# A change to a kernel

A Trainium2 kernel in raw Bass. Each change is traced through the code before it is run; then its result is given, and at the end why.

## The inputs

From the reference program:

~~~python
D_MODEL = 1024
BATCH = 1
SEQ = 512
DEPTH = 2
N_A = DEPTH // 2
N_B = DEPTH - N_A
HEAD_DIM = 64
N_HEADS = D_MODEL // HEAD_DIM
N_META = 16
BLOCK = 128
PAD = BLOCK - N_META
D_DECAY_LORA = max(32, int(round(1.8 * D_MODEL ** 0.5 / 32)) * 32)
D_AAA_LORA = max(32, int(round(1.8 * D_MODEL ** 0.5 / 32)) * 32)
D_MV_LORA = max(32, int(round(1.3 * D_MODEL ** 0.5 / 32)) * 32)
D_GATE_LORA = max(32, int(round(0.6 * D_MODEL ** 0.8 / 32)) * 32)
D_FF = int(math.ceil(8 * D_MODEL / 3 / 256)) * 256
CONV_WIDTH = 3
GN_EPS = 64e-5
RMS_EPS = 1e-6
GRID_W = 64
CTX_LEN = 256
N_MIXERS = 4
WINDOW = 128
WIN_HEADS = 16
WIN_KV = 4
WIN_HD = 64
AX_HEADS = 8
AX_KV = 2
AX_HD = 128
ML_HEADS = 4
ML_DK = 128
ML_DV = 256
ML_CHUNK = 128
D_FF_2 = 2816
ROPE_THETA = 10000.0
EPS = 1e-6
NEG = -1e30
_drawn_inputs = setup_inputs
def setup_inputs(seed=0):
    out = dict(first_inputs(seed))
    for name, value in second_inputs(seed + 1).items():
        if name != "x":
            out[name + "_2"] = value
    return out
def setup_inputs(seed=0):
    import zlib
    import numpy as np
    out = dict(_drawn_inputs(seed))
    spreads = {}
    factors = {'norm_ffn_g': 2.715,
     'ffn_conv_b': 5.246,
     'rw_w1': 8.0,
     'rw_w2': 8.0,
     'rw_lnx_g': 4.271,
     'rw_lnx_b': 7.541,
     'kv_norm_g': 4.759,
     'ctx_2': 2.683,
     'win_q_norm_2': 8.0,
     'win_k_norm_2': 8.0,
     'win_sink_2': 8.0}
    for name, (base, spread) in spreads.items():
        noise = np.random.default_rng([zlib.crc32(name.encode()), seed]).standard_normal(out[name].shape)
        drawn = base * np.exp(spread * noise) if base else spread * noise
        out[name] = jnp.asarray(drawn.astype(out[name].dtype))
    for name, factor in factors.items():
        out[name] = (out[name] * factor).astype(out[name].dtype)
    return out
~~~

## The kernel

This version passes the check below. Parts that the changes do not touch are left out, as marked.

~~~python
from contextlib import ExitStack
import numpy as np
import concourse.bass as bass
from concourse import mybir
F32 = mybir.dt.float32
F32R = mybir.dt.float32r
ALU = mybir.AluOpType
ACT = mybir.ActivationFunctionType
AX = mybir.AxisListType
D = 1024
L = 528
NM = 16
LX = 512
# ... lines 14 to 31 left out
CST = {}
# ... lines 33 to 46 left out
NCSB = 512
# ... lines 48 to 95 left out
    def mat(tag, kt, pairs, rows=128, cols=256):
# ... lines 97 to 103 left out
        for half in range(2):
# ... lines 105 to 133 left out
PLAN = weight_plan()
# ... lines 135 to 142 left out
    def at(self, *key):
        return self.sem, self.count[key]
    def up(self, *key):
        assert self.order[self.made] == key, (self.order[self.made], key)
        self.made += 1
        return self.sem, 1
class Arena:
    def __init__(self, nc, base, size):
        self.nc, self.lo, self.hi = nc, base, base + size
    def left(self, name, shape, dt=F32):
        n = -(-4 * int(np.prod(shape[1:])) // 32) * 32
        at, self.lo = self.lo, self.lo + n
        assert self.lo <= self.hi, (name, self.lo - self.hi)
        return self.nc.alloc_sbuf_tensor_at(name, shape, dt, offset=at)
    def right(self, name, shape, dt=F32):
        n = -(-4 * int(np.prod(shape[1:])) // 32) * 32
        self.hi -= n
        assert self.lo <= self.hi, (name, self.lo - self.hi)
        return self.nc.alloc_sbuf_tensor_at(name, shape, dt, offset=self.hi)
def splits(ntok):
    return [(0, ntok)] if ntok <= 512 else [(0, ntok // 2), (ntok // 2, ntok // 2)]
def flat(ap, ntok):
    return ap.rearrange("p (a b) -> p a b", a=len(splits(ntok)))
# ... lines 166 to 178 left out
def chunks_of(tag, j):
    return [(n, p[2], p[3]) for n, p in enumerate(PLAN) if p[0] == tag and p[1] == j]
def program(nc, d_h, d_ctx, d_vec, d_cst, d_csr, d_csb, d_csw, d_w, d_ada, d_cond, d_out):
    with ExitStack() as ctx:
        def sem(name):
            return ctx.enter_context(nc.semaphore(name))
        def sig(name, order):
            return Sig(sem(name), order)
        def more(before, order):
            return Sig(before.sem, order, before.total)
        psum = ctx.enter_context(nc.psum_tensor("psum", [128, 8, 512], F32))
        slab = ctx.enter_context(nc.sbuf_tensor("slab", [128, SLAB // 4], F32))
        mem = Arena(nc, -(-nc.sbuf_base // 32) * 32 - SLAB, SLAB)
# ... lines 192 to 194 left out
        ones = cst[:, CST["ones"]:CST["ones"] + 128]
        bones = cst[:, CST["bones"]:CST["bones"] + 128]
        bo2 = cst[:, CST["bo2"]:CST["bo2"] + 2]
        eps6 = cst[:, CST["eps"]:CST["eps"] + 1]
        epsg = cst[:, CST["eps"] + 1:CST["eps"] + 2]
        def v(name, i=0, n=1):
            o = VEC[name] + i
            return vec[:, o:o + n]
# ... lines 203 to 209 stand in the diff
        w_lo = sig("w_lo", [(n,) for n in range(NCH)])
        w_used = sig("w_used", [(n,) for n in range(NCH)])
        def w_dma(e, n):
            _, _, _, kt, rows, cols = PLAN[n]
            if n >= NR:
                e.wait_ge(*w_lo.at(n - NR))
            e.dma_start(wraw[0:rows, n % NR, 0:kt * cols], d_w[n, 0:rows, 0:kt * cols]).then_inc(w_in[n % NR], 16)
        def w_split_act(e, n):
            if n >= NCH:
                return
            _, _, _, kt, rows, cols = PLAN[n]
            e.wait_ge(w_in[n % NR], 16 * (n // NR + 1))
            if n >= NH:
                e.wait_ge(*w_used.at(n - NH))
            e.copy(whi[0:rows, n % NH, 0:kt * cols], wraw[0:rows, n % NR, 0:kt * cols]).then_inc(*w_hi.up(n))
        def w_split_dve(e, n):
            if n >= NCH:
                return
            _, _, _, kt, rows, cols = PLAN[n]
            e.wait_ge(*w_hi.at(n))
            e.tensor_tensor(wlo[0:rows, n % NH, 0:kt * cols], wraw[0:rows, n % NR, 0:kt * cols],
                            whi[0:rows, n % NH, 0:kt * cols].bitcast(F32), ALU.subtract).then_inc(*w_lo.up(n))
        def w_view(n):
            _, _, _, kt, rows, cols = PLAN[n]
            f = lambda t: t[0:rows, n % NH, 0:kt * cols].rearrange("p (k c) -> p k c", k=kt)
            return f(whi), f(wlo), cols
        def last_chunk(tag, j):
            return chunks_of(tag, j)[-1][0]
        def splits_ahead(e, split, tag, j):
            for n, _, _ in chunks_of(tag, j):
                split(e, n + NH - 1)
        class Pair:
            def __init__(self, put, name, kt, ntok, rows=128):
                self.hi = put(name + "h", [rows, kt, ntok], F32R)
                self.lo = put(name + "l", [rows, kt, ntok], F32R)
        def lin_pe(e, tag, x, pairs, ntok, need, room, kt=8, bpp=2, set0=0, t0=0, after=None):
            sl = splits(ntok)
            for j in range(pairs):
                b0 = lin_bank(ntok, bpp, set0 + j)
                room(e, j)
                for n, k0, cnt in chunks_of(tag, j):
# ... lines 251 to 270 left out
        def lin_psum(ntok, bpp, j, nb, bw=128):
# ... lines 272 to 274 left out
        def lin_tok_pe(e, tag, x, quads, ntok, need, room, t0=0):
            tiles = [(o, min(128, ntok - o)) for o in range(0, ntok, 128)]
            for j in range(quads):
                for n, k0, cnt in chunks_of(tag, j):
# ... lines 279 to 334 left out
        RMS = ["r0", "f0", "sb", "f1", "fin", "cx", "l0", "f2", "sc", "f3"]
# ... lines 336 to 339 left out
        def rms_act(e, t, src, ntok, sq, rt, bank, there):
            ring = sq.shape[1]
            for k in range(8):
# ... lines 343 to 345 left out
                e.activation(sq[:, k % ring, :], src(k), ACT.Square).then_inc(*n_sq.up(t, k))
            e.wait_ge(*n_ss.at(t, 7))
            for h in range(2):
                e.activation(rt[:, h * ntok // 2:(h + 1) * ntok // 2], rms_psum(ntok, bank, h), ACT.Sqrt, bias=eps6,
                             scale=1.0 / D).then_inc(*n_rt.up(t, h))
        def rms_psum(ntok, bank, h):
            half = ntok // 2
            return psum[:, bank + h, 0:half] if ntok > 512 else psum[:, bank, h * half:(h + 1) * half]
        def rms_pe(e, t, ntok, sq, bank):
            ring = sq.shape[1]
            for k in range(8):
                e.wait_ge(*n_sq.at(t, k))
                for si, (o, ln) in enumerate(splits(ntok)):
                    ins = e.matmul(psum[:, bank + si, 0:ln], ones, sq[:, k % ring, o:o + ln], start=k == 0, stop=k == 7)
# ... lines 360 to 365 left out
        NORMS = ["f0", "f1", "cx", "l0", "f2", "sc", "f3"]
# ... lines 367 to 373 left out
        def norm_dve(e, t, src, ntok, rt, gain, bias, tmp, x, cols, ready):
            e.wait_ge(*n_rc.at(t, 1))
            ready(e)
            for k in range(8):
# ... lines 378 to 380 left out
                e.scalar_tensor_tensor(out=tk, in0=src(k), scalar=gain(k), in1=rt[:, :], op0=ALU.mult,
# ... lines 382 to 390 left out
        def norm_act(e, t, bias, tmp, x, cols):
            for k in range(8):
                e.wait_ge(*n_t.at(t, k))
                if bias is None:
                    e.copy(x.hi[:, k, cols], tmp[:, k % 3, :]).then_inc(*n_hi.up(t, k))
                else:
                    e.activation(x.hi[:, k, cols], tmp[:, k % 3, :], ACT.Identity, bias=bias(k)).then_inc(*n_hi.up(t, k))
        def norm_pool(e, t, tmp, x, cols):
            for k in range(8):
                if k % 3:
# ... lines 401 to 407 stand in the diff
        def add_dve(e, t, tag, h_, ntok, gate=None, set0=0):
            for j in range(4):
                splits_ahead(e, w_split_dve, tag, j)
                for p in range(2):
                    nb = 2 * j + p
                    hv, ps = flat(h_[:, nb, :], ntok), lin_psum(ntok, 2, set0 + j, p)
                    e.wait_ge(*w_used.at(last_chunk(tag, j)))
                    if gate is None:
                        e.tensor_tensor(hv, ps, hv, ALU.add).then_inc(*res.up(t, nb))
                    else:
                        e.scalar_tensor_tensor(out=hv, in0=ps, scalar=gate(nb), in1=hv, op0=ALU.mult,
                                               op1=ALU.add).then_inc(*res.up(t, nb))
        top0 = mem.hi
        vtok = mem.left("vtok", [128, 5, D])
# ... lines 422 to 425 left out
        twa = Pair(mem.right, "twa", 1, L)
# ... lines 427 to 431 left out
        mem.lo = s1b
# ... lines 433 to 436 left out
        mem.lo = st1
# ... lines 438 to 449 left out
        LORA = [("w1", 0, 64, ACT.Tanh), ("a1", 0, 64, ACT.Copy), ("g1a", 0, 128, ACT.Sigmoid), ("g1b", 1, 32, ACT.Sigmoid)]
# ... lines 451 to 473 left out
        def mix_act(e, i, used):
            g = 8 * MIX.index(i)
            for k in range(8):
# ... lines 477 to 479 left out
                e.copy(xs.hi[:, k, :], xt[:, (g + k) % 3, :]).then_inc(*m_hi.up(i, k))
# ... lines 481 to 486 left out
        def lora_act(e, t):
            _, k, rows, func = next(x for x in LORA if x[0] == t)
# ... lines 489 to 494 left out
            e.activation(flat(lt[0:rows, :], L), lin_psum(L, 1, 0, 0, rows), func).then_inc(*l_t.up(t))
            e.wait_ge(*l_t.at(t))
            e.copy(out.hi[o:o + rows, k, :], lt[0:rows, :]).then_inc(*l_hi.up(t))
        def lora_dve(e, t):
            _, k, rows, _ = next(x for x in LORA if x[0] == t)
# ... lines 500 to 512 left out
        def keep_act(e, tag, dst, out):
            for j in range(4):
                splits_ahead(e, w_split_act, tag, j)
                e.wait_ge(*w_used.at(last_chunk(tag, j)))
                for p in range(2):
                    e.activation(flat(dst(2 * j + p), L), lin_psum(L, 2, j, p), ACT.Copy).then_inc(*out.up(2 * j + p))
# ... lines 519 to 540 left out
        def proj_act(e):
# ... lines 542 to 551 left out
            for j in range(4):
                splits_ahead(e, w_split_act, "wv", j)
                e.wait_ge(*w_used.at(last_chunk("wv", j)))
                for ti in range(5):
                    n, q = min(128, L - 128 * ti), 5 * j + ti
                    e.activation(vtok[0:n, ti, 256 * j:256 * j + 256], psum[0:n, q % 8, 0:256],
                                 ACT.Copy).then_inc(*v_out.up(q))
# ... lines 559 to 561 left out
        def proj_dve(e):
# ... lines 563 to 569 left out
            e.wait_ge(*zeroed.at("h", 0))
# ... lines 571 to 588 left out
        def proj_pool(e):
            e.memset(hn[:, :, 0:1], 0.0).then_inc(*zeroed.up("h", 0))
            e.wait_ge(*zeroed.at("h", 0))
# ... lines 592 to 612 left out
        mem.lo = st2
        mem.hi = top0
# ... lines 615 to 650 left out
        def prep_pe(e):
# ... lines 652 to 661 left out
            for k, i, s in PT:
                if s == 2:
# ... lines 664 to 666 left out
                    for ti in range(5):
                        n, c0 = min(128, L - 128 * ti), 32 * ti + 2 * k
                        ins = e.matmul(psum[0:n, 0, c0:c0 + 2], KA[:, i, 128 * ti:128 * ti + n], bo2, start=True, stop=True,
                                       skip_group_check=True)
                    ins.then_inc(*p_bon.up(k))
        def prep_act(e):
# ... lines 673 to 679 left out
            e.copy(tw2.hi[:, 0, :], twa.hi[64:128, 0, :].bitcast(F32)).then_inc(*p_tw.up(0))
            e.copy(tw2.lo[:, 0, :], twa.lo[64:128, 0, :].bitcast(F32)).then_inc(*p_tw.up(1))
            for nb in range(8):
# ... lines 683 to 685 left out
                e.activation(flat(BT[:, nb, :], L), psum[:, 2 * (nb % 4):2 * (nb % 4) + 2, 0:264], ACT.Sigmoid,
                             bias=v("a0", nb)).then_inc(*p_a.up(nb))
# ... lines 688 to 777 left out
        NLN = 4
# ... lines 779 to 785 left out
        ZP = mem.left("ZP", [128, NLN, 4, 128])
# ... lines 787 to 805 left out
        at = lambda *names: [(blk, c) for _, blk, c, s in SCAN if s in names]
# ... lines 807 to 852 left out
        def scan_pe(e):
            for ln, blk, c, s in SCAN:
# ... lines 855 to 895 left out
                elif s[0] == "X":
# ... lines 897 to 899 left out
                    for j in range(2):
                        if s[1] < q.NL - 1:
                            e.matmul(pv[:, j, 0:T], q.X[0:T, 2 + j, 0:T], q.W[0:T, j, 0:T], start=f, stop=False,
                                     skip_group_check=True)
                            f = False
                        ins = e.matmul(pv[:, 2 + j, 0:T], q.W[0:T, j, 0:T], q.X[0:T, 2 + j, 0:T], start=f, stop=True,
                                       skip_group_check=True)
# ... lines 907 to 947 left out
        def scan_act(e):
# ... lines 949 to 951 left out
            for ln, blk, c, s in SCAN:
# ... lines 953 to 983 left out
                elif s == "s3":
                    e.wait_ge(*c_s3.at(blk, c))
                    e.activation(q.U[0:T, :], p1[:, 0:128], ACT.Copy).then_inc(*c_u.up(blk, c))
                elif s == "y":
                    e.wait_ge(*c_y.at(blk, c))
                    e.activation(RA[:, 1, blk, q.tok], psum[:, q.b0, 0:T], ACT.Copy).then_inc(*c_ye.up(blk, c))
        def scan_dve(e):
            e.wait_ge(*p_r.at(7))
            for ln, blk, c, s in SCAN:
                q, T, prev = Lane(ln, blk, c), (128 if c < 4 else 16), before(blk, c)
                p0, p1 = psum[0:T, q.b0, :], psum[0:T, q.b1, :]
                if s == "tr":
# ... lines 996 to 1000 left out
                    e.wait_ge(*zeroed.at("ZP", 0))
# ... lines 1002 to 1031 left out
        def scan_pool(e):
            e.wait_ge(*p_sb.at(4))
            e.memset(ZP[:, :, :, :], 0.0).then_inc(*zeroed.up("ZP", 0))
            for ln, blk, c, s in SCAN:
                q, T, prev = Lane(ln, blk, c), (128 if c < 4 else 16), before(blk, c)
                if s == "tr":
# ... lines 1038 to 1041 left out
                    else:
                        e.wait_ge(*zeroed.at("ZP", 0))
# ... lines 1044 to 1052 left out
        mem.lo = st2 - 128 - 5120
# ... lines 1054 to 1106 left out
        def gate_act(e):
            splits_ahead(e, w_split_act, "g2a", 0)
            for k in range(8):
# ... lines 1110 to 1116 left out
                e.copy(xo1.hi[:, k, :], yc[:, i, :]).then_inc(*o_hi.up(k))
# ... lines 1118 to 1120 left out
        def gate_dve(e):
            e.wait_ge(*c_ye.at(*c_ye.order[-1]))
            for ti in range(5):
                n = min(128, L - 128 * ti)
                vv = vtok[0:n, ti, :].rearrange("p (h x) -> p h x", h=16)
                e.tensor_tensor(vv, vv, sbt[0:n, ti, :].unsqueeze(2).broadcast_to((n, 16, 64)),
                                ALU.mult).then_inc(*o_bon.up(ti))
# ... lines 1128 to 1185 left out
        def ffn_pe(e, F, start):
# ... lines 1187 to 1189 left out
            for half in range(2):
# ... lines 1191 to 1193 left out
                lin_pe(e, (f, "up", half), F.x, 11, ntok, lambda e, k: half or e.wait_ge(*norm_lo(f, k)),
                       lambda e, j: room(e, j, 15 * half), set0=15 * half)
                lin_pe(e, (f, "dn", half), F.hid, 4, ntok, lambda e, k: e.wait_ge(*f_lo.at(f, 11 * half + k)),
                       lambda e, j: room(e, j, 15 * half + 11), kt=11, set0=15 * half + 11)
        def ffn_act(e, F, there, bias):
# ... lines 1199 to 1203 left out
            for half in range(2):
                for j in range(11):
# ... lines 1206 to 1208 left out
                    for val in range(2):
# ... lines 1210 to 1212 left out
                        e.activation(flat(F.U[:, c % 4, lead:lead + ntok], ntok), lin_psum(ntok, 2, 15 * half + j, val),
                                     ACT.Copy).then_inc(*f_u.up(f, c))
# ... lines 1215 to 1218 left out
                    if half and j == 0:
                        e.wait_ge(*w_used.at(last_chunk((f, "dn", 0), 3)))
                    e.copy(F.hid.hi[:, j, :], g).then_inc(*f_hi.up(f, p))
                for j in range(4):
                    splits_ahead(e, w_split_act, (f, "dn", half), j)
        def ffn_dve(e, F, gain, bias, cw, cb, gate, ready):
            f, ntok = F.f, F.ntok
            rms_dve(e, f, ntok, F.rt)
            norm_dve(e, f, lambda k: F.h[:, k, :], ntok, F.rt, gain, bias, F.nt, F.x, slice(0, ntok), ready)
            e.wait_ge(*zeroed.at(f, 0 if cb else 1))
            for half in range(2):
                for j in range(11):
                    p = 11 * half + j
                    splits_ahead(e, w_split_dve, (f, "up", half), j)
# ... lines 1233 to 1247 left out
                tag = (f, "dn", half)
                for j in range(4):
# ... lines 1250 to 1252 left out
                    for q in range(2):
                        nb = 2 * j + q
                        hv, ps = flat(F.h[:, nb, :], ntok), lin_psum(ntok, 2, 15 * half + 11 + j, q)
                        e.wait_ge(*w_used.at(last_chunk(tag, j)))
                        if gate is None:
                            e.tensor_tensor(hv, ps, hv, ALU.add).then_inc(*res.up(f + "ab"[half], nb))
                        else:
                            e.scalar_tensor_tensor(out=hv, in0=ps, scalar=gate(nb), in1=hv, op0=ALU.mult,
                                                   op1=ALU.add).then_inc(*res.up(f + "ab"[half], nb))
        def ffn_pool(e, F, causal):
            f, ntok = F.f, F.ntok
            if causal:
                norm_pool(e, f, F.nt, F.x, slice(0, ntok))
            e.wait_ge(*n_lov.at(f, 6 if causal else 7))
            e.wait_ge(*norm_lo(f, 7))
            e.memset(F.U[:, :, 0:F.lead], 0.0).then_inc(*zeroed.up(f, 0))
            if not causal:
                e.memset(F.U[:, :, ntok + 1:ntok + 2], 0.0).then_inc(*zeroed.up(f, 1))
# ... lines 1271 to 1274 left out
                e.tensor_tensor(g, g, u, ALU.mult).then_inc(*f_g.up(f, p))
                e.wait_ge(*f_hi.at(f, p))
                e.tensor_tensor(F.hid.lo[:, p % 11, :], g, F.hid.hi[:, p % 11, :].bitcast(F32), ALU.subtract).then_inc(*f_lo.up(f, p))
        mem.lo = st1 - (20480 + 8448 + 33792 + 16896)
        F0 = Ffn("f0", hres, L, True, 0)
# ... lines 1280 to 1295 stand in the diff
        b_t = more(m_xt, [(i, k) for i in range(2) for k in range(8)])
        b_hi = more(m_hi, [(i, k) for i in range(2) for k in range(8)])
        b_lo = more(m_lop, [(i, k) for i in range(2) for k in range(8)])
# ... lines 1299 to 1304 stand in the diff
            rms_pe(e, "sb", L, sqs, 0)
            def room(out):
                def f(e, j):
                    if j >= 2:
                        e.wait_ge(*out.at(4 * (j - 2) + 3))
                return f
            lin_pe(e, "sbq", xq, 4, L, lambda e, k: e.wait_ge(*b_lo.at(0, k)), room(b_ql))
            e.wait_ge(*b_ql.at(15))
            lin_pe(e, "sbk", xq, 4, L, lambda e, k: e.wait_ge(*b_lo.at(1, k)), room(b_kl))
            e.wait_ge(*b_kl.at(15))
            def room_v(e, q):
                if q >= 8:
                    e.wait_ge(*b_v.at(q - 8))
            lin_tok_pe(e, "sbv", xq, 4, L, lambda e, k: None, room_v)
        def sbp_act(e):
            rms_act(e, "sb", lambda k: hres[:, k, :], L, sqs, rts, 0, lambda e, k: e.wait_ge(*res.at("f0b", k)))
            for i, tag in enumerate(("sbq", "sbk")):
                for k in range(8):
# ... lines 1323 to 1325 left out
                    e.copy(xq.hi[:, k, :], nts[:, k % 2, :]).then_inc(*b_hi.up(i, k))
                for j in range(4):
                    splits_ahead(e, w_split_act, tag, j)
                    e.wait_ge(*w_used.at(last_chunk(tag, j)))
                    for hh in range(4 * j, 4 * j + 4):
                        r, ps = slice(64 * (hh % 2), 64 * (hh % 2) + 64), lin_psum(L, 2, j, hh // 2 % 2)
                        if i == 0:
                            for d in range(2):
                                e.activation(flat(Qa[64 * d:64 * d + 64, hh, :], L), ps[r], ACT.Copy,
                                             scale=0.125).then_inc(*b_q.up(hh, d))
                        else:
                            e.activation(flat(Ks[r, hh * L:hh * L + L], L), ps[r], ACT.Copy).then_inc(*b_k.up(hh))
            for j in range(4):
# ... lines 1339 to 1348 stand in the diff
            rms_dve(e, "sb", L, rts)
            e.wait_ge(*n_rc.at("sb", 1))
            for i, tag in enumerate(("sbq", "sbk")):
                for k in range(8):
                    if 8 * i + k >= 2:
                        e.wait_ge(*b_lo.at((8 * i + k - 2) // 8, (8 * i + k - 2) % 8))
                    e.scalar_tensor_tensor(out=nts[:, k % 2, :], in0=hres[:, k, :], scalar=v("kvn" if i else "nmix1", k),
                                           in1=rts[:, :], op0=ALU.mult, op1=ALU.mult).then_inc(*b_t.up(i, k))
                for j in range(4):
                    splits_ahead(e, w_split_dve, tag, j)
                    for hh in range(4 * j, 4 * j + 4):
                        r, o = slice(64 * (hh % 2), 64 * (hh % 2) + 64), slice(64 - 64 * (hh % 2), 128 - 64 * (hh % 2))
# ... lines 1361 to 1367 stand in the diff
                            e.wait_ge(*b_k.at(hh))
                            e.tensor_tensor(flat(Ks[o, hh * L:hh * L + L], L), ps[r],
                                            flat(Ks[r, hh * L:hh * L + L], L).bitcast(F32), ALU.subtract).then_inc(*b_kl.up(hh))
            for j in range(4):
                splits_ahead(e, w_split_dve, "sbv", j)
        def sbp_pool(e):
            for i in range(2):
                for k in range(8):
# ... lines 1376 to 1395 stand in the diff
        units = [(hh, q) for hh in range(16) for q in range(3)]
        NU = len(units)
        place, _at = [], 0
        for _, _q in units:
# ... lines 1400 to 1405 left out
        d_cb = sem("d_cb")
        s_cst = sig("s_cst", [(0,), (1,)])
# ... lines 1408 to 1411 left out
        s_m = sig("s_m", [(u, kb) for u in range(NU) for kb in kbs[units[u][1]]])
        s_h = sig("s_h", uu())
        s_l = sig("s_l", uu())
        s_c = sig("s_c", uu())
        s_w = sig("s_w", uu())
        s_pv = sig("s_pv", uu())
        s_oh = more(o_hi, [(b,) for b in range(8)])
# ... lines 1419 to 1434 stand in the diff
                    b0, s2_ = place[u], hh % 2
                    e.wait_ge(*s_l.at(u))
                    if u == 0:
                        e.wait_ge(*s_cst.at(1))
                    for (kb, a, n, bk, col) in ps_:
                        first, bank = 128 * kb, b0 + bk
                        so = offs[kb] + a - first
                        for sv in (sph, spl):
                            ins = e.matmul(psum[:, bank, col:col + n], ntri, sv[:, s2_, so:so + n], start=False, stop=False,
                                           skip_group_check=True)
                        for later in range(kb + 1, 5):
# ... lines 1446 to 1449 left out
                            src = offs[later] + lo_ - 128 * later
                            for sv in (sph, spl):
                                ins = e.matmul(psum[:, bank, col + lo_ - a:col + n], nones, sv[:, s2_, src:src + m],
                                               start=False, stop=False, skip_group_check=True)
                        if a == first:
                            m = min(128, n)
                            ins = e.matmul(psum[:, bank, col:col + m], identR[:, :], negm[:, 0:m], start=False, stop=False,
                                           skip_group_check=True)
                    ins.then_inc(*s_c.up(u))
# ... lines 1459 to 1496 stand in the diff
                    w = u + 2
                    hh, q, ps_, nb, n, so, zv, mv, hv, _ = unit(w)
                    e.wait_ge(*s_m.at(w, kbs[q][-1]))
                    if hh >= 2:
                        e.wait_ge(*s_c.at(3 * (hh - 2) + 2))
                    e.copy(hv, zv).then_inc(*s_h.up(w))
                if 0 <= u < NU:
                    hh, q, ps_, nb, n, so, _, _, _, _ = unit(u)
                    wv = wtt[:, u % 2, 0:nb * n].rearrange("p (a b) -> p a b", a=nb)
# ... lines 1506 to 1509 left out
                if 0 <= u + 3 < NU:
                    w = u + 3
                    hh, q, ps_, nb, n, so, zv, mv, _, _ = unit(w)
# ... lines 1513 to 1516 left out
                if 0 <= u - 1 < NU:
                    hh, q = units[u - 1]
                    if q == 2 and hh % 2:
                        e.wait_ge(*s_pv.at(u - 1))
                        e.copy(flat(XoT.hi[:, hh // 2, :], L), psum[:, 6:8, 0:264]).then_inc(*s_oh.up(hh // 2))
        def sba_dve(e):
            for u in range(-4, NU + 1):
                if 0 <= u + 1 < NU:
                    w = u + 1
                    hh, q, ps_, nb, n, so, zv, mv, hv, lv_ = unit(w)
                    e.wait_ge(*s_h.at(w))
                    e.tensor_tensor(lv_, zv, hv.bitcast(F32), ALU.subtract).then_inc(*s_l.up(w))
                if 0 <= u + 2 < NU:
                    w = u + 2
                    hh, q, ps_, nb, n, so, zv, mv, hv, lv_ = unit(w)
                    e.wait_ge(*s_ln.at(w, 1))
                    e.scalar_tensor_tensor(out=zv, in0=mv, scalar=-0.5, in1=zv, op0=ALU.mult, op1=ALU.add).then_inc(*s_sp.up(w))
                if 0 <= u + 3 < NU:
                    w = u + 3
                    hh, q, ps_, nb, n, so, zv, mv, hv, lv_ = unit(w)
# ... lines 1537 to 1541 left out
                    elif w == 0:
                        e.wait_ge(*b_v.at(19))
                    e.tensor_scalar(f(mv), pv, 0.0, -2.0, ALU.max, ALU.mult).then_inc(*s_ax.up(w, 0))
                    e.wait_ge(*s_ax.at(w, 0))
                    e.tensor_tensor(f(zv), pv, f(mv), ALU.add).then_inc(*s_ax.up(w, 1))
                if 0 <= u - 1 < NU:
                    hh, q = units[u - 1]
                    if q == 2 and hh % 2:
                        e.wait_ge(*s_oh.at(hh // 2))
# ... lines 1551 to 1557 stand in the diff
                for kb in kbs[q]:
                    m, o = min(128, L - 128 * kb), offs[kb] - so
                    e.tensor_tensor(zv[:, o:o + m], zv[:, o:o + m], mlt[:, 0:m], ALU.mult).then_inc(*s_m.up(u, kb))
        mem.hi = top0
        hres1 = mem.right("hres1", [128, 8, L])
        assert mem.hi == top1
        mem.lo = sb0
        F1 = Ffn("f1", hres1, L, True, 1)
        def sbo_pe(e):
            e.wait_ge(*s_ol.at(7))
            def room(e, j):
                if j >= 2:
                    e.wait_ge(*res.at("sbo", 2 * (j - 2) + 1))
            lin_pe(e, "sbo", XoT, 4, L, lambda e, k: None, room)
        def sbo_act(e):
            for j in range(4):
                splits_ahead(e, w_split_act, "sbo", j)
        def sbo_dve(e):
            e.wait_ge(d_sp, 32)
            add_dve(e, "sbo", "sbo", hres1, L)
        x2 = hres1[:, :, NM:L]
        mem.lo = sb0
        finsq = mem.left("finsq", [128, 2, L])
        finrt = mem.left("finrt", [128, L])
        mem.lo = sb0
        qw = mem.right("qw", [128, 8, LX])
        kw = mem.right("kw", [128, 2, LX + LC])
        vw = mem.left("vw", [128, 6, 4, 128])
# ... lines 1586 to 1594 left out
        mem.lo = wx0
# ... lines 1596 to 1602 left out
        mem.lo = rp0
        mem.hi = top1
# ... lines 1605 to 1608 left out
        q_k = more(b_v, [(nb,) for nb in range(2)])
        q_v = more(q_k, [(ti,) for ti in range(6)])
# ... lines 1611 to 1660 left out
        def win_act(e):
# ... lines 1662 to 1668 left out
            for nb in range(2):
                e.activation(kw[:, nb, :].rearrange("p (a b) -> p a b", a=2), lin_psum(LX + LC, 2, 1, nb),
                             ACT.Copy).then_inc(*q_k.up(nb))
            splits_ahead(e, w_split_act, "winv", 0)
            e.wait_ge(*w_used.at(last_chunk("winv", 0)))
            e.wait_ge(*zeroed.at("vw", 0))
            for ti in range(6):
                e.activation(vw[:, ti, :, 0:64], psum[:, ti, 0:256].rearrange("p (h x) -> p h x", h=4),
                             ACT.Copy).then_inc(*q_v.up(ti))
            for j in range(4):
                splits_ahead(e, w_split_act, "winq", j)
                e.wait_ge(*w_used.at(last_chunk("winq", j)))
                for p in range(2):
                    e.activation(flat(qw[:, 2 * j + p, :], LX), lin_psum(LX, 2, j, p), ACT.Copy).then_inc(*q_q.up(2 * j + p))
            e.preload_act_table_set("natural_log_exp_and_others")
            for n, i, s in RT:
# ... lines 1685 to 1695 left out
                elif s == 4:
                    e.wait_ge(*r_c.at(n, 1))
                    for p in range(2):
                        r = slice(64 * p, 64 * p + 64)
                        if n < 2:
                            for d in range(p + 1):
                                e.copy(Kw[64 * d:64 * d + 64, 2 * n + p, :], ap[r]).then_inc(*r_h.up(n, p, d))
                        else:
                            for d in range(2):
                                e.copy(Qaw[64 * d:64 * d + 64, 2 * (n - 2) + p, :], ap[r]).then_inc(*r_h.up(n, p, d))
        def win_dve(e):
# ... lines 1707 to 1717 left out
            norm_dve(e, "cx", lambda k: ctxt[:, k, :], LC, cxrt, lambda k: gc[:, k:k + 1], lambda k: ada[:, 0, k, 1:2], ncnt, xa,
                     slice(LX, LX + LC), lambda e: e.wait_ge(*g_n.at("gc")))
            norm_dve(e, "l0", lambda k: x2[:, k, :], LX, l0rt, lambda k: gl[:, k:k + 1], lambda k: ada[:, 0, k, 0:1], nlnt, xa,
                     slice(0, LX), lambda e: e.wait_ge(*fin_n.at(7)))
# ... lines 1722 to 1749 left out
        def win_pool(e):
            e.wait_ge(*fin_n.at(7))
            e.memset(vw[:, :, :, 64:128], 1.0).then_inc(*zeroed.up("vw", 0))
# ... lines 1753 to 1764 left out
        zo = mem.left("zo", [128, 128])
# ... lines 1766 to 1774 left out
        on = mem.left("on", [128, 2, 2, 128])
# ... lines 1776 to 1818 left out
        def watt_pe(e):
            e.wait_ge(*r_l.at(9, 1))
            e.wait_ge(*r_s.at(9))
            for s, g, q in WATT:
# ... lines 1823 to 1825 left out
                if s == "max":
# ... lines 1827 to 1833 left out
                    if k1 - k0 > 256:
                        e.matmul(flatp[:, c0 + 512:c0 + 640], lhs, Kw[:, kv, k0 + 256:k1], start=True, stop=False,
                                 skip_group_check=True)
# ... lines 1837 to 1843 left out
                elif s == "key":
# ... lines 1845 to 1856 left out
                    e.matmul(ob, oR[:, :], dg[:, i, :, :], start=False, stop=True, skip_group_check=True).then_inc(*t_k.up(g, q))
                elif s == "val":
# ... lines 1859 to 1862 left out
                    ins = e.matmul(psum[:, b, :], vw[:, ts_[q][0], kv, :], Pw[:, n % NP, :], start=q == 0, stop=False,
                                   skip_group_check=True)
                    if q == NQ[g] - 1:
                        e.wait_ge(*t_de.at(g, 3))
                        if g == 0:
                            e.wait_ge(*zeroed.at("zo", 1))
# ... lines 1869 to 1875 left out
        def watt_act(e):
            e.wait_ge(*r_c.at(9, 1))
            e.copy(mk[:, :], csw[:, 0:256]).then_inc(*t_c.up(0))
            e.copy(oR[:, :], ones).then_inc(*t_c.up(1))
            e.copy(iR[:, :], ident).then_inc(*t_c.up(2))
            for s, g, q in WATT:
# ... lines 1882 to 1896 left out
                elif s == "end" and q == 3:
                    cs_ = slice(128 * qb, 128 * qb + 128)
                    e.wait_ge(*t_o.at(g, 1))
                    e.copy(XoW.hi[:, 2 * kv:2 * kv + 2, cs_], on[:, i, :, :]).then_inc(*t_oh.up(g))
# ... lines 1901 to 1945 left out
        def watt_pool(e):
            e.memset(zo[:, 0:64], 0.0).then_inc(*zeroed.up("zo", 0))
            e.memset(zo[:, 64:128], 1.0).then_inc(*zeroed.up("zo", 1))
# ... lines 1949 to 1962 left out
        mem.lo = sb0
        gf0 = mem.left("gf0", [128, 8])
        F2 = Ffn("f2", x2, LX, False)
        mem.lo = sb0
# ... lines 1967 to 1971 left out
        mem.lo = sc0
# ... lines 1973 to 1976 left out
        mem.lo = sb0
# ... lines 1978 to 2000 left out
        def sc_act(e):
            rms_act(e, "sc", lambda k: x2[:, k, :], LX, scsq, scrt, 0, lambda e, k: e.wait_ge(*res.at("f2b", 7)))
            norm_act(e, "sc", lambda k: ada[:, 1, k, 0:1], scnt, xc, slice(0, LX))
            for j in range(12):
                splits_ahead(e, w_split_act, "scin", j)
                e.wait_ge(*w_used.at(last_chunk("scin", j)))
                for p in range(2):
                    nb = 2 * j + p
                    blk, part = divmod(nb, 3)
                    i, ps = blk % 3, lin_psum(LX, 2, j, p)
                    if part == 0:
                        if blk >= 3:
                            e.wait_ge(*y_m.at(blk - 3))
                        e.activation(flat(gb[:, i, :], LX), ps, ACT.Copy).then_inc(*y_b.up(blk))
                    elif part == 1:
                        if blk >= 3:
                            e.wait_ge(*y_u.at(blk - 3))
                        e.activation(flat(gcc[:, i, :], LX), ps, ACT.Copy).then_inc(*y_c.up(blk))
                    else:
                        e.wait_ge(*y_m.at(blk))
                        e.copy(xo3.hi[:, blk, :], co_[:, i, :]).then_inc(*y_hi.up(blk))
            for j in range(4):
                splits_ahead(e, w_split_act, "scout", j)
        def sc_dve(e):
# ... lines 2025 to 2029 left out
            norm_dve(e, "sc", lambda k: x2[:, k, :], LX, scrt, lambda k: gs[:, k:k + 1], lambda k: ada[:, 1, k, 0:1], scnt, xc,
                     slice(0, LX), lambda e: e.wait_ge(*g_n.at("gs")))
            e.wait_ge(*zeroed.at("cu", 1))
# ... lines 2033 to 2055 left out
        def sc_pool(e):
            e.wait_ge(*n_lov.at("sc", 7))
            e.memset(cu_[:, :, 0:1], 0.0).then_inc(*zeroed.up("cu", 0))
            e.memset(cu_[:, :, LX + 1:LX + 2], 0.0).then_inc(*zeroed.up("cu", 1))
# ... lines 2060 to 2068 left out
        def _(e):
# ... lines 2070 to 2077 left out
            ffn_pe(e, F1, lambda e: e.wait_ge(*res.at("sbo", 7)))
# ... lines 2079 to 2107 left out
        def _(e):
# ... lines 2109 to 2113 left out
            for n in range(NCH):
                for F, tag in ((F0, "wo"), (F1, "sbo")):
# ... lines 2116 to 2126 left out
                if n == last_chunk("g2a", 0) + 5:
                    e.wait_ge(*c_ye.at(*c_ye.order[-1]))
                    e.dma_start(hres[:, :, :], d_h).then_inc(d_res, 16)
                if n == last_chunk(("f0", "dn", 1), 3) + 5:
                    e.wait_ge(*res.at("f0b", 7))
# ... lines 2132 to 2138 stand in the diff
                    e.dma_start(hres1[:, :, :], d_spill).then_inc(d_sp, 16)
                if n == last_chunk(("f1", "dn", 1), 3) + 4:
                    e.wait_ge(*res.at("f1b", 7))
                    e.dma_start(ctxt[:, :, :], d_ctx).then_inc(d_cx, 16)
                    e.dma_start(csw[:, :], d_csw).then_inc(d_cw, 16)
# ... lines 2144 to 2152 left out
        def _(e):
# ... lines 2154 to 2163 left out
            ffn_act(e, F1, lambda e, k: e.wait_ge(*res.at("sbo", k)), None)
# ... lines 2165 to 2184 left out
def lay_out(i):
# ... lines 2186 to 2200 left out
    for name, key in (("w0", "rw_w0"), ("a0", "rw_a0"), ("kk", "rw_kk"), ("ka", "rw_ka"), ("rk", "rw_rk"),
# ... lines 2202 to 2223 left out
        up = (i["ffn_up"][l] if l < 2 else i["ffn_w_up_2"][l - 2]).reshape(1024, 2, NF, 128)
        dn = i["ffn_down"][l] if l < 2 else i["ffn_w_down_2"][l - 2]
        for half in range(2):
# ... lines 2227 to 2230 left out
    for n, (tag, j, k, kt, rows, cs) in enumerate(PLAN):
# ... lines 2232 to 2251 left out
~~~

## The check

Each version is built for the chip and then run in the instruction-level simulator with its race detector on. The run must end, and the outputs must be finite and agree with the reference within bounds. A version can fail by a data race, a semaphore race, a deadlock, NaN or inf, wrong values, a read of memory that it has not written, or a refusal by the build. The simulator fills memory that was never written with NaN and refuses most reads of bytes that still belong to an earlier tile. The race detector takes semaphore waits and drains, with what follows from them, as order. Queue order serves between TensorE's matmuls and transposes, except in the row-tile case below; on another engine it does not order a compute instruction's write after an earlier compute instruction's read, whatever the distance. It also counts as data races, when nothing orders them, two engines on one PSUM bank and 32-partition quadrant, reads included; two matmuls from different row tiles of one tiling mode into one bank and quadrant; and two Pool instructions in which different Q7 cores both read or both write the same 16 partitions, the cores being counted from each operand's start partition. A wait on an engine's compute instruction covers its earlier compute instructions. Most reads of SBUF or PSUM bytes last written under another tensor's name are refused, padding included.

## Change 1, to the kernel above

~~~diff
--- before.py
+++ after.py
@@ -203,7 +203,9 @@
         d_par = sem("d_par")
         NR, NH = 3, 3
         wraw = mem.left("wraw", [128, NR, 1024])
+        whi_at = mem.lo
         whi = mem.left("whi", [128, NH, 1024], F32R)
+        wlo_at = mem.lo
         wlo = mem.left("wlo", [128, NH, 1024], F32R)
         w_in = [sem(f"w_in{i}") for i in range(NR)]
         w_hi = sig("w_hi", [(n,) for n in range(NCH)])
@@ -401,7 +403,7 @@
                     e.wait_ge(*n_hi.at(t, k))
                     e.tensor_tensor(x.lo[:, k, cols], tmp[:, k % 3, :], x.hi[:, k, cols].bitcast(F32),
                                     ALU.subtract).then_inc(*n_lop.up(t, k))
-        zeroed = sig("zeroed", [("h", 0), ("ZP", 0), ("f0", 0), ("vt", 0), ("f1", 0), ("vw", 0), ("zo", 0), ("zo", 1),
+        zeroed = sig("zeroed", [("h", 0), ("ZP", 0), ("f0", 0), ("vt", 0), ("vt", 1), ("f1", 0), ("vw", 0), ("zo", 0), ("zo", 1),
                                 ("f2", 0), ("f2", 1), ("cu", 0), ("cu", 1), ("f3", 0), ("f3", 1)])
         RES = ["wo", "f0a", "f0b", "sbo", "f1a", "f1b", "wino", "f2a", "f2b", "scout", "f3a", "f3b"]
         res = sig("res", [(t, nb) for t in RES for nb in range(8)])
@@ -1280,16 +1282,19 @@
         sb0 = mem.lo
         LK = 16 * L + 112
         Qa = mem.left("Qa", [128, 16, L], F32R)
-        Ql = mem.left("Ql", [128, 8, L], F32R)
+        Ql = mem.left("Ql", [128, 16, L], F32R)
         Ks = mem.left("Ks", [128, LK], F32R)
         sx0 = mem.lo
         xq = Pair(mem.left, "xq", 8, L)
-        sqs = mem.left("sbsq", [128, 4, L])
+        top1 = mem.hi
+        mem.hi = top0
+        vt = mem.right("vts", [128, 5, 8, 3, 64])
+        _lo, mem.lo = mem.lo, mem.hi
+        mem.hi = top0
+        sqs = mem.left("sbsq", [128, 2, L])
         rts = mem.left("sbrt", [128, L])
         nts = mem.left("sbnt", [128, 2, L])
-        top1 = mem.hi
-        mem.hi = top0
-        vt = mem.right("vts", [128, 5, D])
+        mem.lo, mem.hi = _lo, mem.hi - 30720
         d_spill = nc.dram_tensor("spill", [128, 8, L], F32, kind="Internal").ap()
         d_sp = sem("d_sp")
         b_z1 = sig("b_z1", [(0,)])
@@ -1299,6 +1304,7 @@
         b_q = sig("b_q", [(hh, d) for hh in range(16) for d in range(2)])
         b_ql = sig("b_ql", [(hh,) for hh in range(16)])
         b_k = sig("b_k", [(hh,) for hh in range(16)])
+        b_zq = sig("b_zq", [(0,), (1,)])
         b_kl = sig("b_kl", [(hh,) for hh in range(16)])
         b_v = more(v_out, [(q,) for q in range(20)])
         def sbp_pe(e):
@@ -1339,10 +1345,11 @@
                 splits_ahead(e, w_split_act, "sbv", j)
                 e.wait_ge(*w_used.at(last_chunk("sbv", j)))
                 if j == 0:
-                    e.wait_ge(*zeroed.at("vt", 0))
+                    e.wait_ge(*zeroed.at("vt", 1))
                 for ti in range(5):
                     n, q = min(128, L - 128 * ti), 5 * j + ti
-                    e.activation(vt[0:n, ti, 256 * j:256 * j + 256], psum[0:n, q % 8, 0:256], ACT.Copy).then_inc(*b_v.up(q))
+                    e.activation(vt[0:n, ti, 2 * j:2 * j + 2, 0::2, :],
+                                 psum[0:n, q % 8, 0:256].rearrange("p (b h x) -> p b h x", b=2, h=2), ACT.Copy).then_inc(*b_v.up(q))
         def sbp_dve(e):
             e.wait_ge(*res.at("f0b", 7))
             e.tensor_scalar(Ks[:, 16 * L:LK], ones[:, 0:112], 0.0, None, ALU.mult).then_inc(*b_z1.up(0))
@@ -1361,7 +1368,7 @@
                         ps = lin_psum(L, 2, j, hh // 2 % 2)
                         if i == 0:
                             e.wait_ge(*b_q.at(hh, 1))
-                            e.scalar_tensor_tensor(out=flat(Ql[r, hh // 2, :], L), in0=ps[r], scalar=0.125,
+                            e.scalar_tensor_tensor(out=flat(Ql[r, hh, :], L), in0=ps[r], scalar=0.125,
                                                    in1=flat(Qa[r, hh, :], L).bitcast(F32), op0=ALU.mult,
                                                    op1=ALU.subtract).then_inc(*b_ql.up(hh))
                         else:
@@ -1376,20 +1383,31 @@
                     e.wait_ge(*b_hi.at(i, k))
                     e.tensor_tensor(xq.lo[:, k, :], nts[:, k % 2, :], xq.hi[:, k, :].bitcast(F32), ALU.subtract).then_inc(*b_lo.up(i, k))
             e.wait_ge(d_sp, 16)
-            e.memset(vt[:, 4, :], 0.0).then_inc(*zeroed.up("vt", 0))
+            e.wait_ge(*b_lo.at(1, 7))
+            e.memset(vt[:, 0:4, :, 1, :], 0.0).then_inc(*zeroed.up("vt", 0))
+            e.memset(vt[:, 4, :, :, :], 0.0).then_inc(*zeroed.up("vt", 1))
+            for p in range(2):
+                o = slice(64 - 64 * p, 128 - 64 * p)
+                e.tensor_scalar(Ql[o, p::2, :], ones[o, 0:1].unsqueeze(1).broadcast_to((64, 8, L)), 0.0, None,
+                                ALU.mult).then_inc(*b_zq.up(p))
         mem.lo = sx0
-        csb = mem.left("csb", [128, NCSB])
-        csr_ = mem.left("csbR", [128, 384], F32R)
-        identR = mem.left("idRs", [128, 128], F32R)
+        _slot = 4096 * ((chunks_of("sbo", 0)[0][0] + 2) % NH)
+        at_hi = Arena(nc, whi_at + _slot, 4096)
+        at_lo = Arena(nc, wlo_at + _slot, 4096)
+        mlt = mem.left("mlt", [128, 128])
+        csr_ = at_hi.left("csbR", [128, 384], F32R)
+        identR = at_lo.left("idRs", [128, 128], F32R)
         NS = 1360
         offs = [0, 528, 928, 1200, 1344]
         sph = mem.left("sph", [128, 2, NS], F32R)
         spl = mem.left("spl", [128, 2, NS], F32R)
         za = mem.left("za", [128, 3, L])
-        zm = mem.left("zm", [128, 3, L])
+        zm = [at.left("zm", [128, L]) for at in (mem, at_hi, at_lo)]
+        _lo = mem.lo
+        csb = mem.left("csb", [128, 384])
+        mem.lo = _lo
         wtt = mem.left("wtt", [128, 2, L])
         ntri, nones, negm = (csr_[:, 128 * q:128 * q + 128] for q in range(3))
-        mlt = csb[:, 384:512]
         UN = [([(2, 256, 272, 0, 0), (3, 384, 144, 0, 272), (4, 512, 16, 0, 416)], 1, 432, 928),
               ([(1, 128, 400, 0, 0)], 1, 400, 528),
               ([(0, 0, 264, 0, 0), (0, 264, 264, 1, 0)], 2, 264, 0)]
@@ -1419,16 +1437,17 @@
         s_ol = sig("s_ol", [(b,) for b in range(8)])
         class XoT:
             hi = Qa[:, :, :].rearrange("p (b two) t -> p b two t", two=2)[:, :, 0, :]
-            lo = Ql
+            lo = Ql[:, :, :].rearrange("p (b two) t -> p b two t", two=2)[:, :, 0, :]
         def unit(u):
             hh, q = units[u]
             ps_, nb, n, so = UN[q]
             i, s2_ = u % 3, hh % 2
-            return (hh, q, ps_, nb, n, so, za[:, i, 0:nb * n], zm[:, i, 0:nb * n], sph[:, s2_, so:so + nb * n],
+            return (hh, q, ps_, nb, n, so, za[:, i, 0:nb * n], zm[i][:, 0:nb * n], sph[:, s2_, so:so + nb * n],
                     spl[:, s2_, so:so + nb * n])
         def sba_pe(e):
             e.wait_ge(*b_v.at(19))
             e.wait_ge(*b_z1.at(0))
+            e.wait_ge(*b_zq.at(1))
             for u in range(-4, NU + 1):
                 if 0 <= u < NU:
                     hh, q, ps_, nb, n_, _, _, _, _, _ = unit(u)
@@ -1459,38 +1478,37 @@
                 if 0 <= u - 1 < NU:
                     w = u - 1
                     hh, q, ps_, nb, n_, so, _, _, _, _ = unit(w)
-                    rows = slice(64 * (hh % 2), 64 * (hh % 2) + 64)
                     e.wait_ge(*s_w.at(w))
                     if q == 0 and hh % 2 == 0 and hh:
                         e.wait_ge(*s_ol.at(hh // 2 - 1))
                     for kb in kbs[q]:
+                        vz = vt[:, kb, hh // 2, hh % 2:hh % 2 + 2, :]
                         for half in (1, 0):
                             a0 = 264 * half
                             a = max(a0, 128 * kb)
                             if a >= a0 + 264:
                                 continue
                             n, src = a0 + 264 - a, offs[kb] - so + a - 128 * kb
-                            ins = e.matmul(psum[rows, 6 + half, a - a0:264], vt[:, kb, 64 * hh:64 * hh + 64],
-                                           wtt[:, w % 2, src:src + n], start=kb == 2, stop=False, skip_group_check=True)
+                            ins = e.matmul(psum[:, 6 + half, a - a0:264], vz,
+                                           wtt[:, w % 2, src:src + n], start=kb == 2 and hh % 2 == 0, stop=False, skip_group_check=True)
                     ins.then_inc(*s_pv.up(w))
                 if 0 <= u + 4 < NU:
                     w = u + 4
                     hh, q, ps_, nb, n_, _, _, _, _, _ = unit(w)
-                    r = slice(64 * (hh % 2), 64 * (hh % 2) + 64)
                     if came[w] is not None:
                         e.wait_ge(*s_w.at(came[w]))
                     seen = set()
                     for (kb, a, n, bk, col) in ps_:
                         o, kc = psum[:, place[w] + bk, col:col + n], hh * L + 128 * kb
                         e.matmul(o, Ks[:, kc:kc + 128], Qa[:, hh, a:a + n], start=bk not in seen, stop=False, skip_group_check=True)
-                        ins = e.matmul(o, Ks[r, kc:kc + 128], Ql[r, hh // 2, a:a + n], start=False, stop=False, skip_group_check=True)
+                        ins = e.matmul(o, Ks[:, kc:kc + 128], Ql[:, hh, a:a + n], start=False, stop=False, skip_group_check=True)
                         seen.add(bk)
                     ins.then_inc(*s_z.up(w))
         def sba_act(e):
             e.wait_ge(*w_used.at(last_chunk("sbv", 3)))
             e.copy(identR[:, :], ident).then_inc(*s_cst.up(0))
-            e.wait_ge(d_cb, 16)
-            e.copy(csr_[:, :], csb[:, 0:384]).then_inc(*s_cst.up(1))
+            e.wait_ge(d_cb, 32)
+            e.copy(csr_[:, :], csb[:, :]).then_inc(*s_cst.up(1))
             e.preload_act_table_set("natural_log_exp_and_others")
             for u in range(-4, NU + 1):
                 if 0 <= u + 2 < NU:
@@ -1551,7 +1569,7 @@
                         e.tensor_tensor(flat(XoT.lo[:, hh // 2, :], L), psum[:, 6:8, 0:264],
                                         flat(XoT.hi[:, hh // 2, :], L).bitcast(F32), ALU.subtract).then_inc(*s_ol.up(hh // 2))
         def sba_pool(e):
-            e.wait_ge(d_cb, 16)
+            e.wait_ge(d_cb, 32)
             for u in range(NU):
                 hh, q, ps_, nb, n, so, zv, _, _, _ = unit(u)
                 e.wait_ge(*s_sp.at(u))
@@ -2132,7 +2150,8 @@
                     e.dma_start(d_spill, hres[:, :, :]).then_inc(d_sp, 16)
                 if n == last_chunk("sbv", 3) + 4:
                     e.wait_ge(*w_used.at(last_chunk("sbv", 3)))
-                    e.dma_start(csb[:, :], d_csb).then_inc(d_cb, 16)
+                    e.dma_start(csb[:, :], d_csb[:, 0:384]).then_inc(d_cb, 16)
+                    e.dma_start(mlt[:, :], d_csb[:, 384:512]).then_inc(d_cb, 16)
                 if n == last_chunk("sbv", 3) + 5:
                     e.wait_ge(*s_pv.at(NU - 1))
                     e.wait_ge(d_sp, 16)
~~~

### Trace

1. The hunks, in order.
- `whi_at`, `wlo_at` record the ring offsets.
- `zeroed` gains ("vt", 1).
- `Ql` grows to [128,16,L]; `vt` becomes [128,5,8,3,64]; `sqs` (ring 2), `rts`, `nts` start at `vt`'s base.
- New semaphore `b_zq`.
- `sbp_act` waits on ("vt", 1) and writes slots `0::2` of `vt`.
- `sbp_dve` writes `Ql[r, hh]`.
- `sbp_pool`: a wait on `b_lo`, two memsets, two zeroing `tensor_scalar` on `Ql`.
- `csr_`, `identR`, `zm[1]`, `zm[2]` move into a slot of `whi`/`wlo`; `mlt` stands alone; `csb` shares bytes with `wtt`.
- `XoT.lo` is the even heads of `Ql`; `sba_pe` waits on `b_zq`.
- Value matmuls use `vz` into all 128 partitions of banks 6, 7; the low-part score matmul uses 128 rows.
- `d_cb` gets two DMAs, waits rise to 32.

2. Layout of `vts`. It is 5·8·3·64·4 = 30720 bytes, at top0−30720. `sqs` 4224, `rts` 2112, `nts` 4224 end at top0−20160; the last line leaves `mem.hi` = top0−50880, although `vt` begins at top0−30720. That costs 20160 bytes. `Ql` grows by 16896. In the attention stage the left side from `sx0` holds 512 + 10880 + 10880 + 6336 + 2112 + 4224 = 34944, against 44544 before; `xq` takes 33792. `SLAB` and the base under `sb0` are left out, so the total cannot be formed. Slot arenas: 1536 + 2112 and 512 + 2112, both under 4096.

3. Does `vt` overwrite `sqs`/`rts`/`nts` while they are read? Pool waits `b_lo.at(1, 7)` before the memsets. That follows `b_hi(1,7)` on ScalarE (after all squares) and, through it, the last `b_t` on VectorE, the last reader of `rts`; the ScalarE wait on `b_t` stands in left-out lines 1323 to 1325. The matmuls reading `sqs` precede `n_rt`. ScalarE writes `vt` only after ("vt", 1). This closes on `e.wait_ge(*b_lo.at(1, 7))`.

4. Do `sqs`, `rts`, `nts` overwrite `hres`? `d_sp` 16 guards `vt` against the spill of `hres`, so the two overlap. `hres1` is 16896 bytes at top0 with `assert mem.hi == top1`, which places the residual in top0−16896..top0. The scratch ends at top0−20160, 3264 bytes below. `rms_act` takes `ring = sq.shape[1]`; its ring waits are left out.

5. Is every byte of `vt` that is read written under its name? Memset 0 covers slot 1 of tiles 0 to 3; memset 1 covers tile 4 whole; ScalarE fills slots 0 and 2, j = 0 giving b 0,1 and j = 3 giving b 6,7, rows 0:128, and 0:16 for tile 4. `vz` for hh = 0 is slots 0:2 (V, zero), for hh = 1 slots 1:3 (zero, V), 128 contiguous columns. TensorE waits `b_v.at(19)`, which follows ("vt", 1), which covers ("vt", 0). No gap remains.

6. Banks 6 and 7. For even hh, q = 0 has kbs 2, 3, 4. kb = 2, half 1 starts bank 7 columns 0:264; half 0 starts bank 6 columns 256:264. Both clear the bits on four quadrants, as the Trainium skill, "PSUM — Partial Sum Buffer", states for a first matmul. q = 1 (kb 1) overwrites columns 128:256 of bank 6, q = 2 (kb 0) overwrites 0:128 and adds elsewhere. The odd head has no start, adds zero on partitions 0:64 and its values onto zeros on 64:128. The next pair waits `s_ol.at(hh // 2 - 1)`. The sums come out right.

7. Score matmul. For hh = 0, `Ks` holds hi on rows 0:64, lo on 64:128; `Ql[64:128, 0]` must be zero. p = 0 zeroes rows 64:128 of even heads, p = 1 rows 0:64 of odd heads: the complement of `Ql[r, hh]`. `XoT.lo[:, b]` overwrites `Ql[:, 2b]` after `s_oh`, hence after `s_pv` of head 2b+1, later on TensorE than the scores of head 2b. `b_zq.at(1)` covers both for TensorE. Earlier users of those bytes finish before `res("f0b", 7)`, which Pool follows through `b_hi`.

8. The new Pool instructions against each other. They issue as memset 0, memset 1, zero p = 0, zero p = 1, with no wait between. Do different cores touch the same 16 partitions? The Trainium skill, "GPSIMD Engine Reference", warns that consecutive Pool instructions are no barrier between Q7 cores. Counting from each operand's start:
- memsets: start 0, core k writes partitions 16k..16k+15, core 4 writes 64..79.
- p = 0: `o` = 64:128, so core 0 writes `Ql` partitions 64..79, core 3 writes 112..127, and they read `ones` there.
- p = 1: `o` = 0:64, cores 0 to 3 on 0..63, the same as the memsets, and disjoint from p = 0.
So memset 1 (core 4) and the p = 0 instruction (core 0) both write partitions 64..79. The bytes differ, but the rule of the check is stated on partitions, not bytes. The only Pool wait, `b_lo.at(1, 7)`, stands before the memsets; `zeroed.up("vt", 1)` is awaited by ScalarE, not by Pool. Nothing orders the pair: a data race, on every schedule.

9. The same instruction against later Pool work. `sba_pool` writes `zv` from partition 0 after `s_sp.at(u)`, which follows scores issued after `b_zq.at(1)`. That side is ordered.

10. The borrowed weight slot. Let s be the first "sbo" chunk; slot (s+2)%3 = (s−1)%3 belongs to the last "sbv" chunk. Lookahead `n + NH - 1` reaches only s+1 during "sbv". `identR` and `csr_` are written after `w_used.at(last_chunk("sbv", 3))`; `zm` after `b_v.at(19)` for w = 0. Chunk s+2 is split in `sbo_act` after its `w_in` wait and `w_used.at(s-1)` only. Its write over `csr_` and `zm[1]` is ordered by ScalarE's earlier wait `s_pv.at(47)` at the tail of `sba_act`; VectorE's `w_hi.at(n)` carries that to `wlo`. The slot is rewritten under `whi`/`wlo` before being read; this holds if "sbo" follows "sbv" in `PLAN`, which is left out.

11. `d_cb` and `csb`. Two DMAs share the semaphore, and both printed waits ask 32, the full count. They issue after `w_used` of the last "sbv" chunk, so `xq` is dead. `wtt` overwrites `csb`: the copy raises `s_cst(1)`, TensorE waits on it before `s_c(0)`; the `wtt` writer's waits are in left-out lines 1506 to 1509.

12. Weighing. Values, coverage and the slot reuse trace clean. Two build questions stay open, the space total and the broadcast operand writing float32r on Pool, on which the Trainium skill does not say; neither shows a refusal in printed lines. The unordered Pool pair of step 8 is certain once the run reaches `sbp_pool`, and the forecast is a data race there.

Verdict before the run: it fails with a data race (chance of passing: 30 in 100).

### Result

The version failed with a data race.

~~~text
RaceCondition: Serialization hazard (Pool instruction with Q7 core 4 writing SBUF partitions 64-79 then Pool instruction with Q7 core 0 writing SBUF partitions 64-79): the earlier instruction is Pool instruction #295 and engine Pool is only synchronized with Pool instructions through #293 when the current instruction issues; two Q7 cores both reading, or both writing, the same 16 SBUF partitions at the same time can corrupt data and hang the Pool engine (seen on trn2 hardware). Make the Pool engine wait for the earlier instruction's completion before it issues the current one.
Earlier instruction:
I-33344 :  PL Memset out=[dt.float32@vts_116_set+6144:[[7680, 128], [1, 1536]]] mode=Const constant=0  update:S[zeroed]++1
Current instruction:
I-33345 :  PL TensorScalarPtr out=[dt.float32r@Ql_112_set+540672:[[8448, 64], [1056, 8], [1, 528]]] in=[dt.float32@cst_50_set+25088:[[390, 64], [0, 8], [0, 528]], 0] op0=AluOpType.mult reverse0=False op1=AluOpType.bypass reverse1=False apply_transpose=False is_tensor_scalar_addr=False is_scalar_tensor_tensor=False is_tensor_tensor_scan=False negate_second_output=False  update:S[b_zq]++1
~~~

## Trying a fix

Step 8 found it: #295, I-33344, is the memset of `vt[:, 4, :, :, :]`, core 4 on partitions 64-79; I-33345 is the p = 0 `tensor_scalar` on `Ql`, core 0 there. Pool must await `zeroed.at("vt", 1)` between them; one wait covers both memsets.

~~~diff
--- before.py
+++ after.py
@@ -1387,4 +1387,5 @@
             e.memset(vt[:, 0:4, :, 1, :], 0.0).then_inc(*zeroed.up("vt", 0))
             e.memset(vt[:, 4, :, :, :], 0.0).then_inc(*zeroed.up("vt", 1))
+            e.wait_ge(*zeroed.at("vt", 1))
             for p in range(2):
                 o = slice(64 - 64 * p, 128 - 64 * p)
~~~

The wait precedes both zeroing instructions, whose partition ranges are disjoint from each other; `sba_pool` comes later through `b_zq` and `s_sp`. The increment awaited is Pool's own preceding one, so no count changes and no cycle arises. What remains is a fault hidden behind this race: the `wtt` bytes over `csb`, the two-slot `sqs` ring, or the borrowed weight slot, whose waits partly stand in left-out lines. The printed ones trace clean. Chance of passing: 84 in 100.

The patched version passed the check.

The pass confirms that one wait on `zeroed.at("vt", 1)` is enough in the simulator and that no second fault lay behind the race; the patched version was not run on a chip. The patch cures the fault. It gives up only the overlap of the two `vt` memsets with the `Ql` zeroing that follows on Pool. Step 9 finds the later Pool work of `sba_pool` ordered, so that side needs no further wait.

## Why change 1 failed

The rule comes from the message and the check: two Pool instructions in which different Q7 cores both read or both write the same 16 partitions need a wait or an explicit drain between them, even when their tensors differ. Before the change a memset of tile 4, `e.memset(vt[:, 4, :], 0.0)`, stood there too, but its printed Pool neighbours all start at partition 0, so each core kept its own partitions. The message says that such a pair can corrupt data and hang the Pool engine, as seen on trn2 hardware.

The trace in hindsight. Step 8 decided it, with the right pair, cores and partitions. It calls `b_lo.at(1, 7)` the only Pool wait, which is not so: `e.wait_ge(d_sp, 16)` and the waits in the loop also stand before the memsets. None of them lies between the pair, so the conclusion stands.

Step 2 has three false statements. "leaves `mem.hi` = top0−50880" and "That costs 20160 bytes": `mem.hi = top0` is set before the scratch and `left` moves only `lo`, so `mem.hi` ends at top0−30720 and nothing is lost. "against 44544 before": 2048 + 1536 + 512 + 21760 + 6336 + 6336 + 4224 = 42752.

The open build doubts of step 12, the space total and the float32r broadcast write on Pool, are settled: the version built and ran. The patched version adds only one wait, so the coverage and value findings of steps 5 to 7 hold in the simulator. Steps 3, 4, 6, 9, 10 and 11 rested partly on left-out lines.

To carry over. When a change adds or moves a Pool instruction, or takes away a wait between two, count the Q7 cores from each operand's start partition. Where the starts differ, look for two instructions in which different cores both read or both write the same 16 partitions, even in different tensors. Then check that a wait, direct or through another engine, or an explicit drain makes Pool see the earlier one complete before the later one issues.
